# A change to a kernel

A Trainium2 kernel in Tile. Each change is traced through the code before it is run; then its result is given, and at the end why.

## The inputs

From the reference program:

~~~python
D_MODEL = 1024
BATCH = 1
SEQ = 1024
DEPTH = 1
CHUNK = 64
Q_BLOCK = 128
CONV_WIDTH = D_MODEL // 2
CONV_K = 3
DA_HEADS = 4
DA_HEAD_DIM = 64
DA_V_DIM = 2 * DA_HEAD_DIM
DA_QK_WIDTH = 2 * DA_HEADS * DA_HEAD_DIM
DA_V_WIDTH = DA_HEADS * DA_V_DIM
D_FF = 2816
ROPE_THETA = 10000.0
NORM_EPS = 1e-6
LAMBDA_STD = 0.1
IN_SPLITS = [CONV_WIDTH, CONV_WIDTH, CONV_WIDTH, DA_QK_WIDTH, DA_QK_WIDTH, DA_V_WIDTH, D_MODEL, D_MODEL]
IN_WIDTH = sum(IN_SPLITS)
kernel_name = "hybrid_conv_diffattn_macaron_block"
_drawn_inputs = setup_inputs
def setup_inputs(seed: int = 0) -> dict:
    key = jax.random.key(seed)
    ks = jax.random.split(key, 24)
    f32 = jnp.float32
    def w(k, shape, fan_in):
        return jax.random.normal(k, shape, f32) * (fan_in ** -0.5)
    def gain(k, shape):
        return 1.0 + 0.02 * jax.random.normal(k, shape, f32)
    L = DEPTH
    return {
        "x": jax.random.normal(ks[0], (BATCH, SEQ, D_MODEL), f32),
        "norm_ffn1": gain(ks[1], (L, D_MODEL)),
        "ffn1_gate": w(ks[2], (L, D_MODEL, D_FF), D_MODEL),
        "ffn1_up": w(ks[3], (L, D_MODEL, D_FF), D_MODEL),
        "ffn1_down": w(ks[4], (L, D_FF, D_MODEL), D_FF),
        "norm_mix": gain(ks[5], (L, D_MODEL)),
        "w_in": w(ks[6], (L, D_MODEL, IN_WIDTH), D_MODEL),
        "b_gate": 0.01 * jax.random.normal(ks[7], (L, 2 * D_MODEL), f32),
        "conv_w": w(ks[8], (L, CONV_K, CONV_WIDTH), CONV_K),
        "w_conv_out": w(ks[9], (L, CONV_WIDTH, D_MODEL), CONV_WIDTH),
        "lambda_q1": LAMBDA_STD * jax.random.normal(ks[10], (L, DA_HEAD_DIM), f32),
        "lambda_k1": LAMBDA_STD * jax.random.normal(ks[11], (L, DA_HEAD_DIM), f32),
        "lambda_q2": LAMBDA_STD * jax.random.normal(ks[12], (L, DA_HEAD_DIM), f32),
        "lambda_k2": LAMBDA_STD * jax.random.normal(ks[13], (L, DA_HEAD_DIM), f32),
        "subln_g": gain(ks[14], (L, DA_V_DIM)),
        "w_attn_out": w(ks[15], (L, DA_V_WIDTH, D_MODEL), DA_V_WIDTH),
        "w_o": w(ks[16], (L, D_MODEL, D_MODEL), D_MODEL),
        "norm_ffn2": gain(ks[17], (L, D_MODEL)),
        "ffn2_gate": w(ks[18], (L, D_MODEL, D_FF), D_MODEL),
        "ffn2_up": w(ks[19], (L, D_MODEL, D_FF), D_MODEL),
        "ffn2_down": w(ks[20], (L, D_FF, D_MODEL), D_FF),
        "norm_final": gain(ks[21], (D_MODEL,)),
    }
def setup_inputs(seed=0):
    import zlib
    import numpy as np
    out = dict(_drawn_inputs(seed))
    spreads = {}
    factors = {'norm_ffn1': 4.77,
     'b_gate': 26.346,
     'lambda_q1': 200.0,
     'subln_g': 41.768,
     'norm_ffn2': 21.657,
     'norm_final': 20.915,
     'lambda_q2': 43.28,
     'lambda_k2': 8.0}
    for name, (base, spread) in spreads.items():
        noise = np.random.default_rng([zlib.crc32(name.encode()), seed]).standard_normal(out[name].shape)
        drawn = base * np.exp(spread * noise) if base else spread * noise
        out[name] = __import__('jax').numpy.asarray(drawn.astype(out[name].dtype))
    for name, factor in factors.items():
        out[name] = (out[name] * factor).astype(out[name].dtype)
    return out
~~~

## The kernel

This version passes the check below. Parts that the changes do not touch are left out, as marked.

~~~python
import math
from collections import deque
from contextlib import ExitStack
import numpy as np
import concourse.bass as bass
import concourse.tile as tile
from concourse import mybir
from concourse._compat import with_exitstack
from concourse.masks import make_identity
F32 = mybir.dt.float32
F32R = mybir.dt.float32r
AF = mybir.ActivationFunctionType
ALU = mybir.AluOpType
AX = mybir.AxisListType
P = 128
SEQ = 1024
TH = 512
D = 1024
DFF = 2816
NFP = DFF // 256
NWP = 20
EPS = 1e-6
HEADS = 4
LAM_INIT = 0.8 - 0.6 * math.exp(-0.3 * 0)
NEG_BIG = -1.5e38
C_G1, C_GM, C_G2, C_GF = 0, 8, 16, 24
C_BG = 32
C_CW = 48
C_SUB = 60
C_N = 61
SCHEME = {
    1: (((0, 0, 1), (1, 1, 1)), ((0, 0, 1), (1, 1, 1)), ((0, 0, 1), (1, 1, 1))),
    2: (((1, 0, 1), (1, 1, 1)), ((0, 0, 1),), ((1, 0, 1), (1, 1, -1))),
    3: (((0, 0, 1),), ((0, 1, 1), (1, 1, -1)), ((0, 1, 1), (1, 1, 1))),
    4: (((1, 1, 1),), ((1, 0, 1), (0, 0, -1)), ((0, 0, 1), (1, 0, 1))),
    5: (((0, 0, 1), (0, 1, 1)), ((1, 1, 1),), ((0, 0, -1), (0, 1, 1))),
    6: (((1, 0, 1), (0, 0, -1)), ((0, 0, 1), (0, 1, 1)), ((1, 1, 1),)),
    7: (((0, 1, 1), (1, 1, -1)), ((1, 0, 1), (1, 1, 1)), ((0, 0, 1),)),
}
SCHEME[8] = ((), ((1, 0, 1),), ())
SCHEME[9] = ((), ((0, 1, 1),), ())
PLAIN = {(0, 0): 2, (1, 0): 8, (0, 1): 9, (1, 1): 5}
ORDER_PAIR = (2, 4, 5, 3, 1, 7, 6)
ORDER_RES = (5, 3, 1, 7, 4, 2, 6)
class Blocks:
    def __init__(self, k, nk):
        self.k, self.nk = k, nk
        self.q = [[None, None], [None, None]]
        self.made = {}
        self.left = {}
    def tiles(self, i):
        k = self.k
        if i not in self.made:
            self.made[i] = (k.t("Q", [P, self.nk, TH], F32R), k.t("Q", [P, self.nk, TH], F32R))
        hi, lo = self.made[i]
        def one(c):
            k.combo(SCHEME[i][1], lambda kk, t: self.q[kk][t][:, c, :], hi[:, c], lo[:, c], k.b_hi_act, k.b_lo_pool, "b")
        return [lambda c=c: one(c) for c in range(self.nk)]
    def plan(self, i):
        if i in self.left or i in self.made:
            return
        self.left[i] = deque()
        def first():
            self.left[i].extend(self.tiles(i))
        self.left[i].append(None)
        def step():
            l = self.left[i]
            if not l:
                return
            if l[0] is None:
                l.popleft()
                first()
            l.popleft()()
        for _ in range(self.nk):
            self.k.bg.append(step)
        self.step = step
    def get(self, i):
        if i not in self.left and i not in self.made:
            self.plan(i)
        l = self.left[i]
        if l and l[0] is None:
            l.popleft()
            l.extend(self.tiles(i))
        while l:
            l.popleft()()
        return self.made[i]
class K:
    BUFS = {"Q": 18, "A": 4, "F": 4, "C": 10, "Sa": 2, "Sb": 2}
    AHEAD = 4
    BG = 4
    HP = 400
    add_pool = 0.75
    lo_pool = 0.25
    b_lo_pool = 0.25
    b_hi_act = 0.85
    def __init__(self, ctx, tc, io):
        self.tc = tc
        self.nc = tc.nc
        self.io = io
        self.n = 0
        ep = lambda **kw: ctx.enter_context(tc.tile_pool(**kw))
        self.sb = ep(name="sb", bufs=1)
        self.psum = ep(name="psum", bufs=1, space=bass.MemoryType.PSUM)
        self.dram = ep(name="dram", bufs=1, space=bass.MemoryType.DRAM)
        self.acc = {}
        self.queue = deque()
        self.bg = deque()
        self.rot = self.na = 0
        self.half = None
    def t(self, tag, shape, dtype=F32, bufs=None):
        self.n += 1
        return self.sb.tile(shape, dtype, tag=tag, name=f"{tag}_{self.n}", bufs=bufs or self.BUFS.get(tag, 1))
    def C(self, dtype=F32):
        return self.t("C", [P, TH], dtype)
    PS_BUFS = {"ps": 2, "sc": 2, "ot": 1, "at": 1}
    def ps(self, tag="ps"):
        self.n += 1
        w = SEQ if tag == "sc" else TH
        return self.psum.tile([P, w], F32, tag=tag, name=f"{tag}_{self.n}", bufs=self.PS_BUFS[tag])
    def psd(self):
        kind = ("ps", "sc", "half", "at", "ot", "sc", "half", "ps")[self.rot % 8]
        self.rot += 1
        if kind == "half":
            return self.half
        r = self.ps(kind)
        if kind == "sc":
            self.half = r[:, TH:]
            return r[:, :TH]
        return r
    def dt(self, name, shape):
        return self.dram.tile(shape, F32, tag=name, name=name)
    def submit(self, prep, run):
        self.queue.append((run, prep()))
        if len(self.queue) > self.AHEAD:
            self.step()
    def step(self):
        run, a = self.queue.popleft()
        run(a)
    def flush(self):
        while self.queue:
            self.step()
        self.rot, self.half = 0, None
    def background(self, n=None):
        for _ in range(min(len(self.bg), n or self.BG)):
            self.bg.popleft()()
    def share(self, key, frac):
        a = self.acc.get(key, 0.0) + frac
        hit = a >= 1.0 - 1e-9
        self.acc[key] = a - 1.0 if hit else a
        return hit
    def tt(self, out, a, b, op, pool=0.0, key="tt"):
        e = self.nc.gpsimd if self.share(key, pool) else self.nc.vector
        e.tensor_tensor(out, a, b, op)
    def split(self, src, hi, lo, hi_act=1.0, lo_pool=0.0, key="s"):
        if self.share(key + "h", hi_act):
            self.nc.scalar.copy(hi, src)
        else:
            self.nc.vector.tensor_copy(hi, src)
        self.tt(lo, src, hi.bitcast(F32), ALU.subtract, lo_pool, key + "l")
    def combo(self, terms, get, hi, lo, hi_act, lo_pool, key):
        a = get(terms[0][0], terms[0][1])
        if len(terms) == 2:
            b = get(terms[1][0], terms[1][1])
            s = self.t("S" + key, [P, TH])
            n = 1
            for d in a.shape[1:]:
                n *= d
            s = s[:, :n]
            if len(a.shape) == 3:
                s = s.rearrange("p (a b) -> p a b", b=a.shape[2])
            self.tt(s, a, b, ALU.add if terms[1][2] > 0 else ALU.subtract, self.add_pool, "add")
            a = s
        self.split(a, hi, lo, hi_act, lo_pool, key)
    def make_a(self, i, get, nk):
        self.na += 1
        o = self.t("AF"[self.na % 2], [P, 2, nk, P], F32R)
        self.combo(SCHEME[i][0], get, o[:, 0], o[:, 1], 1.0, self.lo_pool, "a")
        return o
    def mm3(self, ps, a, b, nk):
        hi, lo = b
        mm = self.nc.tensor.matmul
        for k in range(nk):
            mm(ps, a[:, 0, k], hi[:, k], start=k == 0, stop=False)
            mm(ps, a[:, 0, k], lo[:, k], start=False, stop=False)
            mm(ps, a[:, 1, k], hi[:, k], start=False, stop=k == nk - 1)
    def load_raw(self, src):
        r = self.t("Q", [P, 2, 8, P])
        self.nc.sync.dma_start(r, src)
        return r
    def pair_jobs(self, raw, B, done, order=ORDER_PAIR):
        nc = self.nc
        left, C = {}, {}
        for i in order:
            for (o, t, s) in SCHEME[i][2]:
                left[o, t] = left.get((o, t), 0) + 1
        def job(n, i):
            def prep():
                return self.make_a(i, lambda o, k: raw[:, o, 4 * k : 4 * k + 4, :], 4)
            def run(a):
                b = B.get(i)
                ps = self.psd()
                self.mm3(ps, a, b, 4)
                if n + 1 < len(order):
                    B.plan(order[n + 1])
                self.background()
                for (o, t, s) in SCHEME[i][2]:
                    if (o, t) not in C:
                        C[o, t] = self.C()
                        if s > 0:
                            nc.scalar.copy(C[o, t], ps)
                        else:
                            nc.scalar.mul(C[o, t], ps, -1.0)
                    else:
                        nc.vector.tensor_tensor(C[o, t], C[o, t], ps, ALU.add if s > 0 else ALU.subtract)
                    left[o, t] -= 1
                    if left[o, t] == 0:
                        done(o, t, C[o, t])
            return prep, run
        return [job(n, i) for n, i in enumerate(order)]
    def plain_jobs(self, raws, B, dones):
        made, acc = {}, {}
        def job(x, o, t, n, kk):
            def prep():
                if t == 0:
                    self.na += 1
                    a = made[x, o, kk] = self.t("AF"[self.na % 2], [P, 2, 4, P], F32R)
                    self.split(raws[x][:, o, 4 * kk : 4 * kk + 4, :], a[:, 0], a[:, 1], 1.0, self.lo_pool, "a")
                return made[x, o, kk]
            def run(a):
                hi, lo = B.get(PLAIN[kk, t])
                if n == 0:
                    acc[x, o, t] = self.psd()
                ps = acc[x, o, t]
                mm = self.nc.tensor.matmul
                for q in range(4):
                    mm(ps, a[:, 0, q], hi[:, q], start=n == q == 0, stop=False)
                    mm(ps, a[:, 0, q], lo[:, q], start=False, stop=False)
                    mm(ps, a[:, 1, q], hi[:, q], start=False, stop=n == 1 and q == 3)
                self.background()
                if n == 1:
# ... lines 241 to 245 left out
    def two(self, a, b, first):
        if first:
            return [a[0], b[0], a[1], b[1]] + a[2:] + b[2:]
        return [x for ab in zip(a, b) for x in ab]
    def res_chunk(self, B, Wq, h, nk, scale, done=None, pre=None):
# ... lines 251 to 255 left out
        def job(n, i, j):
            def prep():
                if n == 0 and j == 0:
                    B.get(i)
                if j == 0 and n + 1 < 7:
                    B.plan(ORDER_RES[n + 1])
                return self.make_a(i, lambda o, k: Wq[o][k][:, :nk, j * P : (j + 1) * P], nk)
            def run(a):
                b = B.get(i)
                ps = self.psd()
                self.mm3(ps, a, b, nk)
                self.background(2 if done is None else None)
                for (o, t, s) in SCHEME[i][2]:
                    hs = h[o][t][:, j, :]
                    nc.vector.scalar_tensor_tensor(hs, ps, scale * s, hs, ALU.mult, ALU.add)
                    if done is not None and last[o, t] == i:
                        done(o, t, j)
            return prep, run
        for n, i in enumerate(ORDER_RES):
            if n == 4 and pre is not None:
                pre()
            for j in range(4):
                self.submit(*job(n, i, j))
    def rstd(self, ps, n, width, light=False):
        nc = self.nc
        y = self.C()[:, :width]
        v = self.C()[:, :width]
        nc.scalar.activation(y, ps, AF.Abs_reciprocal_sqrt, bias=self.eps, scale=1.0 / n)
        nc.vector.tensor_scalar(v, ps, 0.5 / n, 0.5 * EPS, ALU.mult, ALU.add)
        a = self.C()[:, :width]
        if light:
            nc.scalar.activation(a, y, AF.Square)
            nc.gpsimd.tensor_tensor(v, a, v, ALU.mult)
        else:
            nc.vector.tensor_tensor(a, y, y, ALU.mult)
            nc.vector.tensor_tensor(v, a, v, ALU.mult)
        nc.vector.scalar_tensor_tensor(a, v, -1.5, y, ALU.add, ALU.mult)
        return a
    def setup(self):
        nc = self.nc
        self.cst = self.t("cst", [P, C_N])
        nc.sync.dma_start(self.cst, self.io["consts"])
        self.ones = self.t("ones", [P, P])
        nc.vector.memset(self.ones, 1.0)
        self.eps = self.t("eps", [P, 1])
        nc.vector.memset(self.eps, EPS)
        self.ng = self.t("ng", [P, 32])
        nc.vector.tensor_scalar(self.ng, self.cst[:, 0:32], -1.0, None, ALU.mult)
    def ffn_loads(self, wg, wu):
        return [self.load_raw(wg[0]), self.load_raw(wu[0])]
    def ffn_in(self, raws, B, wg, wu, gd, j0=0):
        nc = self.nc
        for j in range(j0, NFP):
            rg, ru = raws
            G = {}
            def gate_done(o, t, c, G=G):
                G[o, t] = c
                nc.scalar.activation(c, c, AF.Silu)
            def up_done(o, t, c, G=G, j=j):
                g = G[o, t]
                self.tt(g, g, c, ALU.mult, 0.75, "gu")
                nc.sync.dma_start(gd[o][t][:, j, :], g)
            if j == 0:
                jobs = self.plain_jobs((rg, ru), B, (gate_done, up_done))
            else:
                jobs = self.two(self.pair_jobs(rg, B, gate_done), self.pair_jobs(ru, B, up_done), False)
            for n, (p, r) in enumerate(jobs):
                if n == 2 and j + 1 < NFP:
                    raws = [self.load_raw(wg[j + 1]), self.load_raw(wu[j + 1])]
                self.submit(p, r)
    OUT = 0.25, 0.25, 0.75, 0.85
    CH = ((0, 3), (3, 7), (7, 11))
    def ffn_out(self, hsrc, gd, wd, done, pre=None):
# ... lines 329 to 332 left out
        for c, (j0, j1) in enumerate(self.CH):
            nk = j1 - j0
            B = Blocks(self, nk)
# ... lines 336 to 349 left out
            if c == len(self.CH) - 1:
                done.h = h
                self.res_chunk(B, Wq, h, nk, 0.5, done, pre)
            else:
                self.res_chunk(B, Wq, h, nk, 0.5)
        self.lo_pool, self.b_lo_pool, self.add_pool, self.b_hi_act = normal
    def load_h(self, src):
        h = [[None, None], [None, None]]
        for t in range(2):
            for o in range(2):
                h[o][t] = self.t("Q", [P, 4, TH])
                self.nc.sync.dma_start(h[o][t], src[o][t])
        return h
class Finish:
    def __init__(self, k, gcol, spill):
        self.k, self.gcol, self.spill = k, gcol, spill
        self.h = None
        self.st, self.cnt = {}, {0: 0, 1: 0}
        self.B = Blocks(k, 4)
    def __call__(self, o, t, j):
        k, nc = self.k, self.k.nc
        src = self.h[o][t][:, j, :]
        sq = k.C()
        nc.scalar.activation(sq, src, AF.Square)
        if t not in self.st:
            self.st[t] = sq
        else:
            k.tt(self.st[t], self.st[t], sq, ALU.add)
        if self.B.q[o][t] is None:
            self.B.q[o][t] = k.t("Q", [P, 4, TH])
        c = self.gcol + 4 * o + j
        nc.scalar.activation(self.B.q[o][t][:, j, :], src, AF.Copy, scale=k.ng[:, c : c + 1])
        if self.spill is not None and j == 3:
            nc.sync.dma_start(self.spill[o][t], self.h[o][t])
        self.cnt[t] += 1
        if self.cnt[t] == 8:
            k.bg.append(lambda: self.scale(t))
            for a in range(2):
                for b in range(4):
                    k.bg.append(lambda a=a, b=b: self.apply(t, a, b))
            self.after(t)
    def scale(self, t):
        k = self.k
        ps = k.psd()
        with k.tc.high_priority(offset=k.HP):
            k.nc.tensor.matmul(ps, k.ones, self.st[t], start=True, stop=True)
            self.r = k.rstd(ps, D, TH)
    def apply(self, t, a, b):
        u = self.B.q[a][t][:, b, :]
        with self.k.tc.high_priority(offset=self.k.HP):
            self.k.tt(u, u, self.r, ALU.mult, 0.35, "u")
    def after(self, t):
        for i in (2, 8) if t == 0 else (5, 9):
            self.B.plan(i)
class Start:
    def __init__(self, k, x, wg, wu, gd):
        nc = k.nc
        self.k, self.gd = k, gd
        self.h = [[None, None], [None, None]]
        raws = [k.t("Q", [P, 2, 8, P]) for _ in range(2)]
        self.st, self.r, self.s, self.A, self.acc, self.G = {}, {}, {}, {}, {}, {}
        self.B = Blocks(k, 4)
        self.B.q = self.h
        dma = nc.sync.dma_start
        for kk in range(2):
            q = slice(4 * kk, 4 * kk + 4)
            h = self.h[kk][0] = k.t("Q", [P, 4, TH])
            dma(h[:, 0:2], x[kk][0][:, 0:2])
            dma(raws[0][:, 0, q], wg[:, 0, q])
            dma(h[:, 2:4], x[kk][0][:, 2:4])
            dma(raws[0][:, 1, q], wg[:, 1, q])
            for o in range(2):
                dma(raws[1][:, o, q], wu[:, o, q])
            self.s[kk, 0] = k.t("Q", [P, 4, TH], F32R), k.t("Q", [P, 4, TH], F32R)
        for kk in range(2):
            self.h[kk][1] = k.t("Q", [P, 4, TH])
            dma(self.h[kk][1], x[kk][1])
            self.s[kk, 1] = k.t("Q", [P, 4, TH], F32R), k.t("Q", [P, 4, TH], F32R)
        self.raws = raws
    WARM = 20
    def gain(self, o, j, neg=False):
        c = C_G1 + 4 * o + j
        return (self.k.ng if neg else self.k.cst)[:, c : c + 1]
    def operand(self, o, t, js):
        nc = self.k.nc
        hi, lo = self.s[o, t]
        for j in js:
            src = self.h[o][t][:, j]
            nc.scalar.activation(hi[:, j], src, AF.Copy, scale=self.gain(o, j))
            nc.vector.scalar_tensor_tensor(lo[:, j], src, self.gain(o, j), hi[:, j].bitcast(F32), ALU.mult, ALU.subtract)
    def squares(self, o, t, pool):
        k, nc = self.k, self.k.nc
        for j in range(4):
            sq = k.C()
            nc.scalar.activation(sq, self.h[o][t][:, j], AF.Square)
            if t not in self.st:
                self.st[t] = sq
            else:
                k.tt(self.st[t], self.st[t], sq, ALU.add, pool, "st")
    def norm(self, t):
        k, nc = self.k, self.k.nc
        ps = k.psd()
        nc.tensor.matmul(ps, k.ones, self.st[t], start=True, stop=True)
        self.r[t] = k.rstd(ps, D, TH)
    def apply(self, t, o):
        for j in range(4):
            u = self.h[o][t][:, j]
            self.k.nc.vector.scalar_tensor_tensor(u, u, self.gain(o, j, True), self.r[t], ALU.mult, ALU.mult)
    def weights(self, x, o, kk):
        k = self.k
        k.na += 1
        a = self.A[x, o, kk] = k.t("AF"[k.na % 2], [P, 2, 4, P], F32R)
        k.split(self.raws[x][:, o, 4 * kk : 4 * kk + 4, :], a[:, 0], a[:, 1], 1.0, 0.5, "pa")
    def mm(self, x, o, t, kk):
        k = self.k
        if kk == 0:
            self.acc[x, o] = k.psd()
        ps, a, (hi, lo) = self.acc[x, o], self.A[x, o, kk], self.s[kk, t]
        for q in range(4):
            for n, (y, z) in enumerate(((0, hi), (0, lo), (1, hi))):
                k.nc.tensor.matmul(ps, a[:, y, q], z[:, q], start=kk == q == n == 0, stop=kk == 1 and q == 3 and n == 2)
    def ev(self, x, o, t):
        k, nc = self.k, self.k.nc
        c = k.C()
        nc.vector.scalar_tensor_tensor(c, self.acc.pop((x, o)), -1.0, self.r[t], ALU.mult, ALU.mult)
        if x == 0:
            nc.scalar.activation(c, c, AF.Silu)
            self.G[o, t] = c
        else:
            g = self.G[o, t]
            k.tt(g, g, c, ALU.mult, 1.0, "gu")
            nc.sync.dma_start(self.gd[o][t][:, 0, :], g)
    def run(self, load):
        k = self.k
        XO = [(0, 0), (0, 1), (1, 0), (1, 1)]
        B = self.B.get
        warm = k.psd()
        for _ in range(self.WARM):
            k.nc.tensor.matmul(warm[:, :P], k.ones, k.ones, start=True, stop=True)
        self.operand(0, 0, (0, 1))
        self.weights(0, 0, 0)
        self.operand(0, 0, (2, 3))
        self.mm(0, 0, 0, 0)
        for x, o in XO[1:]:
            self.weights(x, o, 0)
            self.mm(x, o, 0, 0)
        self.squares(0, 0, 0.25)
        self.operand(1, 0, range(4))
        for o in range(2):
            self.weights(0, o, 1)
        self.mm(0, 0, 0, 1)
        self.squares(1, 0, 0.0)
        for o in range(2):
            self.weights(1, o, 1)
        self.operand(0, 1, range(4))
        self.squares(0, 1, 0.25)
        self.norm(0)
        self.mm(0, 1, 0, 1)
        self.operand(1, 1, range(4))
        self.squares(1, 1, 0.25)
        raws = load()
        self.mm(1, 0, 0, 1)
        self.ev(0, 0, 0)
        self.ev(0, 1, 0)
        self.mm(1, 1, 0, 1)
        self.ev(1, 0, 0)
        self.ev(1, 1, 0)
        for x, o in XO[:2]:
            self.mm(x, o, 1, 0)
        self.apply(0, 0)
        self.norm(1)
        for x, o in XO[2:]:
            self.mm(x, o, 1, 0)
        B(2)
        self.apply(0, 1)
        self.mm(*XO[0], 1, 1)
        B(4)
        for x, o in XO[1:]:
            self.mm(x, o, 1, 1)
        self.apply(1, 1)
        for x, o in XO:
            self.ev(x, o, 1)
        self.apply(1, 0)
        self.B.plan(5)
        return raws
class FinishMix(Finish):
    def __init__(self, k, gcol, spill):
        super().__init__(k, gcol, spill)
        self.ud = {x: k.dt(f"ud{x[0]}{x[1]}", [P, 4, TH]) for x in ((0, 1), (1, 0))}
    def apply(self, t, a, b):
        super().apply(t, a, b)
        if a != t:
            self.k.nc.sync.dma_start(self.ud[a, t][:, b, :], self.B.q[a][t][:, b, :])
class FinishOut(Finish):
    def apply(self, t, a, b):
        super().apply(t, a, b)
        self.k.nc.sync.dma_start(self.k.io["out"][a, t, :, b, :], self.B.q[a][t][:, b, :])
    def after(self, t):
        pass
class Mixer:
    def __init__(self, k):
        self.k = k
        d = k.dt
        self.qk = {(w, p): d(f"qk{w}{p}", [4, 64, SEQ]) for w in "qk" for p in range(2)}
        self.vd = [d(f"vd{h}", [P, SEQ]) for h in range(HEADS)]
        self.yd = [[d(f"yd{a}{t}", [P, 2, TH]) for t in range(2)] for a in range(2)]
        self.od = [[d(f"od{a}{t}", [P, 2, TH]) for t in range(2)] for a in range(2)]
        self.gd = [[d(f"gd{w}{j}", [P, 4, TH]) for j in range(4)] for w in range(2)]
        self.zd = [d(f"zd{j}", [P, SEQ]) for j in range(4)]
    def constants(self):
        k, nc = self.k, self.k.nc
        self.ident = k.t("ident", [P, P])
        make_identity(nc, self.ident)
        mm = k.C()
        nc.gpsimd.memset(mm[:, 0:192], 0.0)
        nc.gpsimd.memset(mm[0:1, 0:64], 1.0)
        nc.gpsimd.memset(mm[0:1, 128:192], NEG_BIG)
        self.mask = k.t("msk", [P, 192], F32R)
        nc.vector.tensor_copy(self.mask, mm[:, 0:192])
# ... lines 569 to 581 left out
    def rope_done(self, which, p):
        k, nc = self.k, self.k.nc
        X = {}
# ... lines 585 to 603 left out
    def v_done(self, p):
        def done(o, t, c):
            self.k.nc.sync.dma_start(self.vd[2 * p + o][:, t * TH : (t + 1) * TH], c)
        return done
    def conv_done(self, j):
        k, nc = self.k, self.k.nc
        X, Z = {}, {}
# ... lines 611 to 628 left out
    def bg_done(self, jp):
        k, nc = self.k, self.k.nc
        def done(o, t, c):
            zc = k.C()
            nc.sync.dma_start(zc, self.zd[2 * jp + o][:, t * TH : (t + 1) * TH])
            k.tt(c, c, zc, ALU.mult, 1.0, "bg")
            nc.sync.dma_start(self.yd[jp][t][:, o, :], c)
        return done
    def gate_bias(self, w, j, o):
        c = C_BG + 8 * w + j + 4 * o
        return self.k.cst[:, c : c + 1]
    def gate_done(self, w, j):
        k, nc = self.k, self.k.nc
        def done(o, t, c):
            if w == 0:
                nc.scalar.activation(c, c, AF.Sigmoid, bias=self.gate_bias(w, j, o))
            nc.sync.dma_start(self.gd[w][j][:, 2 * o + t, :], c)
        return done
    PAIRS = ([("k", 0), ("q", 0), ("v", 0), ("k", 1), ("q", 1), ("v", 1)]
             + [("c", 0), ("c", 1), ("b", 0), ("c", 2), ("c", 3), ("b", 1)]
             + [("g", 0, j) for j in range(4)] + [("g", 1, j) for j in range(4)])
    def loads(self):
        k = self.k
        r = [k.load_raw(k.io["w_in"][0]), k.load_raw(k.io["w_in"][1])]
        self.cs = k.t("Q", [P, 2, SEQ])
        k.nc.sync.dma_start(self.cs, k.io["rope"])
        return r
    def done(self, idx):
        pr = self.PAIRS[idx]
        return {"k": lambda: self.rope_done("k", pr[1]), "q": lambda: self.rope_done("q", pr[1]),
                "v": lambda: self.v_done(pr[1]), "c": lambda: self.conv_done(pr[1]),
                "b": lambda: self.bg_done(pr[1]), "g": lambda: self.gate_done(pr[1], pr[2])}[pr[0]]()
    def head(self, h):
# ... lines 662 to 666 left out
        for s in range(2):
            kds = []
            for a in range(2):
                kd = k.C()
                for r in range(2):
                    nc.sync.dma_start(kd[64 * r : 64 * r + 64, :], self.qk["k", p][c0 + s][:, a * TH : (a + 1) * TH])
                kds.append(kd)
            yield
            for a, kd in enumerate(kds):
# ... lines 676 to 680 left out
        for a in range(2):
            vraws.append(k.C())
            nc.sync.dma_start(vraws[a], self.vd[h][:, a * TH : (a + 1) * TH])
        yield
        for a, vraw in enumerate(vraws):
            tp = k.ps("at")
            for b in range(4):
                nc.tensor.transpose(tp[:, b * P : (b + 1) * P], vraw[:, b * P : (b + 1) * P], self.ident)
            src = tp.rearrange("p (b n) -> p b n", n=P)
            k.split(src, v[:, 0, 4 * a : 4 * a + 4], v[:, 1, 4 * a : 4 * a + 4], 1.0, 0.0, "v")
            yield
    def load_q(self, h, qp):
        k, nc = self.k, self.k.nc
        p, c0 = h // 2, 2 * (h % 2)
        qraw = k.t("C", [P, 2, 256])
        for r in range(2):
            nc.sync.dma_start(qraw[64 * r : 64 * r + 64], self.qk["q", p][c0 : c0 + 2, :, qp * 256 : (qp + 1) * 256].rearrange("s f n -> f s n"))
        qs = self.qs[h, qp] = k.t("A", [P, 2, 2, 256], F32R)
        yield
        nc.scalar.copy(qs[:, 0], qraw)
        nc.gpsimd.tensor_tensor(qs[:, 1], qraw, qs[:, 0].bitcast(F32), ALU.subtract)
    def score(self, h, qp, qb, s):
        k, nc = self.k, self.k.nc
        qs, kst = self.qs[h, qp], self.kv[h][0]
        n = (2 * qp + qb + 1) * P
        sc = k.ps("sc")
        for a in range(0, n, TH):
            w = min(TH, n - a)
            for hl in range(2):
                nc.tensor.matmul(sc[:, a : a + w], qs[:, hl, s, qb * P : (qb + 1) * P], kst[:, s, a : a + w],
                                 start=hl == 0, stop=hl == 1 and a + w < n)
        nc.tensor.matmul(sc[:, n - 64 : n], self.mask[:, 0:128], self.mask[:, 128:192], start=False, stop=True)
        self.sc[h, qp, qb, s] = sc[:, :n]
    def peak(self, h, qp, qb, s):
        k, nc = self.k, self.k.nc
        sc = self.sc[h, qp, qb, s]
        if s == 0:
            self.e[h, qp, qb] = k.t("Q", [P, 2, SEQ]), k.t("sm", [P, 8], bufs=4)
        sm = self.e[h, qp, qb][1]
        nc.vector.tensor_reduce(sm[:, s : s + 1], sc, AX.X, ALU.max)
    def expo(self, h, qp, qb, s):
        k, nc = self.k, self.k.nc
        sc = self.sc.pop((h, qp, qb, s))
        e, sm = self.e[h, qp, qb]
        nc.scalar.mul(sm[:, 2 + s : 3 + s], sm[:, s : s + 1], -0.125)
        nc.scalar.activation(e[:, s, : sc.shape[1]], sc, AF.Exp, bias=sm[:, 2 + s : 3 + s], scale=0.125, accum_out=sm[:, 4 + s : 5 + s])
    def combine(self, h, qp, qb):
        k, nc = self.k, self.k.nc
        e, sm = self.e[h, qp, qb]
        n = (2 * qp + qb + 1) * P
        nc.vector.reciprocal(sm[:, 6:8], sm[:, 4:6])
        nc.vector.tensor_tensor(sm[:, 7:8], sm[:, 7:8], self.nlam, ALU.mult)
        nc.gpsimd.tensor_scalar(e[:, 0, :n], e[:, 0, :n], sm[:, 6:7], 1.0, ALU.mult, ALU.mult)
        nc.vector.scalar_tensor_tensor(e[:, 0, :n], e[:, 1, :n], sm[:, 7:8], e[:, 0, :n], ALU.mult, ALU.add)
    def turn(self, h, qp, i):
        k, nc = self.k, self.k.nc
        if i > qp:
            return
        tp = k.ps("at").rearrange("p (b q n) -> p b q n", b=2, q=2)
        for b in range(2):
            for qb in range(2):
                if not (i == qp and b == 1 and qb == 0):
                    e = self.e[h, qp, qb][0]
                    nc.tensor.transpose(tp[:, b, qb], e[:, 0, (2 * i + b) * P : (2 * i + b + 1) * P], self.ident)
        self.tp[h, qp, i] = tp
    def turned(self, h, qp, i):
# ... lines 747 to 749 left out
        tp = self.tp.pop((h, qp, i))
        at = self.at[h, qp, i] = k.t("A", [P, 2, 2, 2, P], F32R)
        if i == qp:
            for b in range(2):
                k.split(tp[:, b, b:], at[:, 0, b, b:], at[:, 1, b, b:], 1.0, 0.0, "at")
            for qb in range(2):
                self.e.pop((h, qp, qb))
        else:
            k.split(tp, at[:, 0], at[:, 1], 1.0, 0.0, "at")
    def av(self, h, qp, i):
        k, nc = self.k, self.k.nc
        if i > qp:
            return
        at = self.at.pop((h, qp, i))
        v = self.kv[h][1]
        if i == 0:
            self.ot[h, qp] = k.ps("ot")[:, :256]
        ot = self.ot[h, qp]
        for b in range(2):
            f = 1 if i == qp and b == 1 else 0
            for m, (x, y) in enumerate(((0, 0), (0, 1), (1, 0))):
                nc.tensor.matmul(ot[:, f * P :], v[:, x, 2 * i + b], at[:, y, b, f:].rearrange("p q n -> p (q n)"),
                                 start=i == 0 and b == 0 and m == 0, stop=i == qp and b == 1 and m == 2)
    def result(self, h, qp):
        k, nc = self.k, self.k.nc
        osb = k.C()[:, :256]
        nc.scalar.activation(osb, self.ot.pop((h, qp)), AF.Copy)
        q0 = (qp % 2) * 256
        nc.sync.dma_start(self.od[h // 2][qp // 2][:, h % 2, q0 : q0 + 256], osb)
    def attend(self, fill, late):
        self.tp, self.at, self.ot = {}, {}, {}
        units = [(h, qp) for h in range(HEADS) for qp in (range(4) if h % 2 == 0 else range(3, -1, -1))]
        for _ in self.head(0):
            pass
# ... lines 784 to 788 left out
        for n in range(len(units) + 2):
            u = units[n] if n < len(units) else None
            p = units[n - 1] if 0 < n <= len(units) else None
            on = lambda f, x, *a: f(*x, *a) if x is not None else None
            ql = self.load_q(*units[n + 1]) if n + 1 < len(units) else empty
            if n % 4 == 1 and n // 4 + 1 < HEADS:
                nxt = self.head(n // 4 + 1)
            next(nxt, None)
# ... lines 797 to 819 left out
            on(self.expo, u, 1, 0)
            if p is not None and p[1] > 0:
                self.av(*p, 0)
            fill()
# ... lines 824 to 829 left out
            on(self.expo, u, 1, 1)
            if p is not None and p[1] > 1:
                self.av(*p, 1)
            fill()
            on(self.turn, p, 3)
            on(self.turned, p, 3)
            if p is not None and p[1] > 2:
                self.av(*p, 2)
            on(self.combine, u, 1)
# ... lines 839 to 842 left out
    def plain(self, idxs, f):
        k, nc = self.k, self.k.nc
        H = {(0, 0): f.B.get(2), (1, 1): f.B.get(5)}
# ... lines 846 to 854 left out
        def weights(i, o):
            if i not in raw:
                raw[i] = k.load_raw(k.io["w_in"][i])
            r = []
            for kk in range(2):
                a = k.t("F", [P, 2, 4, P], F32R)
                k.split(raw[i][:, o, 4 * kk : 4 * kk + 4, :], a[:, 0], a[:, 1], 1.0, 0.5, "pw")
                r.append(a)
            return r
        ws = weights(*todo[0])
        yield
        late = None
        for n, (i, o) in enumerate(todo):
            a = ws
            _, w, j = self.PAIRS[i]
            for t in range(2):
                ps = k.ps()
                c = 0
                for kk in range(2) if t == 0 else (1, 0):
                    hi, lo = H[kk, t]
                    for q in range(4):
                        for x, y in ((0, hi), (0, lo), (1, hi)):
                            nc.tensor.matmul(ps, a[kk][:, x, q], y[:, q], start=c == 0, stop=c == 23)
                            c += 1
                        if q == 1 and late is not None:
                            late()
                            late = None
                        if q % 2:
                            yield
                def late(ps=ps, o=o, t=t, w=w, j=j):
                    g = k.C()
                    nc.scalar.copy(g, ps)
                    nc.sync.dma_start(self.gd[w][j][:, 2 * o + t, :], g)
                if t == 0 and n + 1 < len(todo):
                    ws = weights(*todo[n + 1])
                if t == 1 and o == 0 and i + 1 in idxs:
                    raw[i + 1] = k.load_raw(k.io["w_in"][i + 1])
        late()
    def split_y(self, src):
        k = self.k
        r = k.t("Q", [P, 2, 2, TH], F32R)
        for j in range(2):
            k.split(src[:, j], r[:, 0, j], r[:, 1, j], 0.7, 0.4, "y")
        return r
    def merge(self, w, yq, wsrc, m):
        k, nc = self.k, self.k.nc
        def weights(j, o):
            raw = k.t("C", [P, 4, P])
            nc.sync.dma_start(raw, wsrc[j][:, o])
            a = k.t("F", [P, 2, 4, P], F32R)
            k.split(raw, a[:, 0], a[:, 1], 1.0, 0.5, "ma")
            return a
        def gates(j, o, t):
            g = k.C()
            nc.sync.dma_start(g, self.gd[w][j][:, 2 * o + t, :])
            if w == 1:
                nc.scalar.activation(g, g, AF.Sigmoid, bias=self.gate_bias(w, j, o))
            return g
        todo = [(j, o) for j in range(4) for o in range(2)]
        G = 2
        ws = {x: weights(*x) for x in todo[:G]}
        for n in range(0, len(todo), G):
            for t in range(2):
                for i, (j, o) in enumerate(todo[n : n + G]):
                    g = gates(j, o, t)
                    a = ws[j, o] if t == 0 else ws.pop((j, o))
                    ps = k.ps()
                    c = 0
                    for kk in range(4):
                        if c == 6:
                            yield
                        b = yq[kk // 2][t]
                        for x, y in ((0, 0), (0, 1), (1, 0)):
                            nc.tensor.matmul(ps, a[:, x, kk], b[:, y, kk % 2], start=c == 0, stop=c == 11)
                            c += 1
                    if t == 1 and n + G < len(todo):
                        ws[todo[n + G + i]] = weights(*todo[n + G + i])
                    ms = m[o][t][:, j]
                    if w == 0:
                        nc.scalar.copy(ms, ps)
                        nc.gpsimd.tensor_tensor(ms, ms, g, ALU.mult)
                    else:
                        nc.vector.tensor_tensor(g, ps, g, ALU.mult)
                        k.tt(ms, ms, g, ALU.add, 0.5, "ms")
                    yield
    NPLAIN = 4
    def run(self, raws, f, load_h, done, pre):
        k, nc, io = self.k, self.k.nc, self.k.io
        B = f.B
        self.kv, self.qs, self.e, self.sc = {}, {}, {}, {}
        raws = list(raws)
        ns = NWP - self.NPLAIN
        def project(jobs):
            for n, (p, r) in enumerate(jobs):
                if n == 2 and len(raws) < ns:
                    raws.append(k.load_raw(io["w_in"][len(raws)]))
                k.submit(p, r)
        project(k.plain_jobs(raws[:2], B, [self.done(0), self.done(1)]))
        for idx in range(2, ns):
            project(k.pair_jobs(raws[idx], B, self.done(idx)))
        k.flush()
        ET = mybir.EngineType
        with k.tc.manual_schedule(engines={ET.PE, ET.DVE, ET.Activation, ET.Pool}):
            m = [[k.t("Q", [P, 4, TH]) for t in range(2)] for a_ in range(2)]
            yq = [[None, None], [None, None]]
            def values():
                for t in range(2):
                    for a in range(2):
                        yq[a][t] = k.t("Q", [P, 2, 2, TH], F32R)
                        y = [k.C(), k.C()]
                        for j in range(2):
                            nc.sync.dma_start(y[j], self.yd[a][t][:, j])
                        yield
                        for j in range(2):
                            k.split(y[j], yq[a][t][:, 0, j], yq[a][t][:, 1, j], 1.0, 1.0, "y")
            oq = [[None, None], [None, None]]
            def normed():
                for t in (1, 0):
                    ys, pss = {}, {}
                    for a in range(2):
                        oq[a][t] = k.t("Q", [P, 2, 2, TH], F32R)
                        for j in range(2):
                            ys[a, j] = k.C()
                            nc.sync.dma_start(ys[a, j], self.od[a][t][:, j])
                    yield
                    for x, y in ys.items():
                        sq = k.C()
                        nc.scalar.activation(sq, y, AF.Square)
                        pss[x] = k.psd()
                        nc.tensor.matmul(pss[x], k.ones, sq, start=True, stop=True)
                        yield
                    for (a, j), y in ys.items():
                        r = k.rstd(pss[a, j], P, TH, True)
                        nc.vector.scalar_tensor_tensor(y, y, self.gsub, r, ALU.mult, ALU.mult)
                        k.split(y, oq[a][t][:, 0, j], oq[a][t][:, 1, j], 1.0, 0.0, "oq")
                        yield
            def filling():
                yield from self.plain(range(ns, NWP), f)
                for _ in late:
                    pass
                yield from self.merge(0, yq, io["w_conv_out"], m)
            late = values()
            fill = filling()
            next(fill)
            self.attend(lambda: next(fill, None), late)
        k.rot, k.half = 0, None
        for _ in normed():
            next(fill, None)
            next(fill, None)
        for _ in fill:
            pass
        for _ in self.merge(1, oq, io["w_attn_out"], m):
            pass
        W = [[None, None], [None, None]]
        for o in range(2):
            for kk in range(2):
                W[o][kk] = k.t("Q", [P, 4, TH])
                nc.sync.dma_start(W[o][kk], io["w_o"][kk, o])
        done.h = load_h()
        Bm = Blocks(k, 4)
        Bm.q = m
        k.res_chunk(Bm, W, done.h, 4, 1.0, done, pre)
@with_exitstack
def block_kernel(ctx, tc, io):
    k = K(ctx, tc, io)
    quads = lambda name: [[k.dt(f"{name}{o}{t}", [P, 4, TH]) for t in range(2)] for o in range(2)]
    gquads = lambda name: [[k.dt(f"{name}{o}{t}", [P, NFP, TH]) for t in range(2)] for o in range(2)]
    h1d, h2d = quads("h1d"), quads("h2d")
    g1d, g2d = gquads("g1d"), gquads("g2d")
    xq = [[io["x"][o, t] for t in range(2)] for o in range(2)]
    raws = {}
    k.setup()
    ET = mybir.EngineType
    with tc.manual_schedule(engines={ET.PE, ET.DVE, ET.Activation, ET.Pool}):
        f = Start(k, xq, io["ffn1_gate"][0], io["ffn1_up"][0], g1d)
        r = f.run(lambda: [k.load_raw(io[n][1]) for n in ("ffn1_gate", "ffn1_up")])
    k.ffn_in(r, f.B, io["ffn1_gate"], io["ffn1_up"], g1d, 1)
    f = FinishMix(k, C_GM, h1d)
    mix = Mixer(k)
    mix.constants()
    k.ffn_out(xq, g1d, io["ffn1_down"], f, lambda: raws.update(m=mix.loads()))
    f2 = Finish(k, C_G2, h2d)
    mix.run(raws["m"], f, lambda: k.load_h(h1d), f2,
            lambda: raws.update(f2=k.ffn_loads(io["ffn2_gate"], io["ffn2_up"])))
    k.ffn_in(raws["f2"], f2.B, io["ffn2_gate"], io["ffn2_up"], g2d)
    f = FinishOut(k, C_GF, None)
    k.ffn_out(h2d, g2d, io["ffn2_down"], f)
    k.flush()
    k.background(100)
def _pairs(w, cols):
    kt = w.shape[0] // P
    a = w.reshape(kt, P, -1, P)[:, :, cols]
    a = a.reshape(kt, P, len(cols) // 2, 2, P)
    return np.ascontiguousarray(a.transpose(2, 1, 3, 0, 4))
def _quads(w):
    kt = w.shape[0] // P
    a = w.reshape(2, kt // 2, P, 2, TH)
    return np.ascontiguousarray(a.transpose(0, 3, 2, 1, 4))
def _cols(v):
    return v.reshape(-1, P).T
def _rope():
    p = (10000.0 ** (np.arange(0, 64, 2) / 64.0)).astype(np.float32)
    inv = np.float32(1.0) / p
    ang = (np.arange(SEQ, dtype=np.float32)[:, None] * inv[None, :]).astype(np.float64)
    cos, sin = np.cos(ang).astype(np.float32), np.sin(ang).astype(np.float32)
    return np.stack([np.tile(cos.T, (4, 1)), np.tile(sin.T, (4, 1))], axis=1)
def _w_in(w):
    c = {"xc": 0, "bg": 512, "cg": 1024, "q": 1536, "k": 2048, "v": 2560, "gc": 3072, "ga": 4096}
    tiles = []
    for kind, *r in Mixer.PAIRS:
        if kind in "kq":
            for half in range(2):
                tiles.append(np.concatenate([c[kind] + (4 * r[0] + i) * 64 + 32 * half + np.arange(32) for i in range(4)]))
        elif kind == "v":
            tiles += [c["v"] + (2 * r[0] + o) * P + np.arange(P) for o in range(2)]
        elif kind == "c":
            tiles += [c[n] + r[0] * P + np.arange(P) for n in ("xc", "cg")]
        elif kind == "b":
            tiles += [c["bg"] + (2 * r[0] + o) * P + np.arange(P) for o in range(2)]
        else:
            tiles += [c["gc" if r[0] == 0 else "ga"] + (r[1] + 4 * o) * P + np.arange(P) for o in range(2)]
    return _pairs(w[:, np.concatenate(tiles)], list(range(2 * NWP)))
def kernel(**inputs):
    import concourse.bacc as bacc
    from concourse.bass_utils import run_bass_kernel_spmd
    i = {n: np.asarray(a) for n, a in inputs.items()}
    seq = list(range(DFF // P))
    far = [0, 4, 1, 5, 2, 6, 3, 7]
    def down(w):
        return _quads(w.reshape(NFP, 2, P, D).transpose(1, 0, 2, 3).reshape(DFF, D))
# ... lines 1085 to 1107 left out
    io = {n: nc.dram_tensor(f"in_{n}", a.shape, F32, kind="ExternalInput").ap() for n, a in arrays.items()}
    io["out"] = nc.dram_tensor("out_0", (2, 2, P, 4, TH), F32, kind="ExternalOutput").ap()
    with tile.TileContext(nc, schedule_with_timeline_sim=True) as tc:
        block_kernel(tc, io)
    r = run_bass_kernel_spmd(nc, [{f"in_{n}": a for n, a in arrays.items()}], core_ids=[0])
# ... lines 1113 to 1116 left out
~~~

## The check

Each version is built for the chip and then run in the instruction-level simulator with its race detector on. The run must end, and the outputs must be finite and agree with the reference within bounds. A version can fail by a data race, a semaphore race, a deadlock, NaN or inf, wrong values, a read of memory that it has not written, or a refusal by the build. The simulator fills memory that was never written with NaN and refuses most reads of bytes that still belong to an earlier tile. Tile gives a tile its slot at its first write; tiles of one tag take their slots in the order in which the code first writes them, while other ready work may be reordered; a deadlock over slots is found when the kernel is built.

## Change 1, to the kernel above

~~~diff
--- before.py
+++ after.py
@@ -106,7 +106,7 @@
         self.queue = deque()
         self.bg = deque()
         self.rot = self.na = 0
-        self.half = None
+        self.halves = deque()
     def t(self, tag, shape, dtype=F32, bufs=None):
         self.n += 1
         return self.sb.tile(shape, dtype, tag=tag, name=f"{tag}_{self.n}", bufs=bufs or self.BUFS.get(tag, 1))
@@ -118,13 +118,13 @@
         w = SEQ if tag == "sc" else TH
         return self.psum.tile([P, w], F32, tag=tag, name=f"{tag}_{self.n}", bufs=self.PS_BUFS[tag])
     def psd(self):
-        kind = ("ps", "sc", "half", "at", "ot", "sc", "half", "ps")[self.rot % 8]
+        kind = ("sc", "ps", "sc", "at", "half", "ot", "half", "ps")[self.rot % 8]
         self.rot += 1
         if kind == "half":
-            return self.half
+            return self.halves.popleft()
         r = self.ps(kind)
         if kind == "sc":
-            self.half = r[:, TH:]
+            self.halves.append(r[:, TH:])
             return r[:, :TH]
         return r
     def dt(self, name, shape):
@@ -139,7 +139,7 @@
     def flush(self):
         while self.queue:
             self.step()
-        self.rot, self.half = 0, None
+        self.rot, self.halves = 0, deque()
     def background(self, n=None):
         for _ in range(min(len(self.bg), n or self.BG)):
             self.bg.popleft()()
@@ -997,7 +997,7 @@
             fill = filling()
             next(fill)
             self.attend(lambda: next(fill, None), late)
-        k.rot, k.half = 0, None
+        k.rot, k.halves = 0, deque()
         for _ in normed():
             next(fill, None)
             next(fill, None)
~~~

### Trace

1. The diff, hunk by hunk.
 - `__init__`: the single `self.half` becomes a deque `self.halves`.
 - `psd`: the 8-step rotation becomes sc, ps, sc, at, half, ot, half, ps. A "half" pops the oldest saved `r[:, TH:]`, and each "sc" appends one. The PSUM tags are ps (2 slots), sc (2 slots of two banks), ot (1) and at (1).
 - `flush`: clears the deque together with `rot`.
 - `Mixer.run`: the same reset before `normed()`.

2. Names and space. `self.half` was used in `__init__`, `psd`, `flush` and the reset in `Mixer.run`, and all four are changed. `PS_BUFS` is unchanged: 2 + 2*2 + 1 + 1 = 8 banks, exactly the eight the Trainium skill gives (PSUM page). Each half is [P, 512] fp32, one full 2 KiB bank, so a `start=True` in it clears no other accumulator's bits.

3. Can the deque be popped empty? Calls 0 and 2 append; calls 4 and 6 pop. Per period that is two in and two out, FIFO. Call 8 appends before call 12 pops. A reset sets `rot` to 0 with an empty deque, and call 0 is "sc" again. No IndexError arises, and no half is handed out twice.

4. Slot lifetimes in a steady run. The sc tile of call 0 is used until call 4, and that of call 2 until call 6. Call 8 needs the first of these slots, call 10 the second. In `pair_jobs` each result is drained in the same `run`, so calls 4 and 6 have finished their work in code order before calls 8 and 10. That closes for short-lived results. The open question is accumulators that stay alive over several calls.

5. `Start.run` holds such accumulators. `setup` makes no `psd` call, so `rot` starts at 0:
 - call 0, sc tile S0: `warm`
 - call 1, ps: acc(0,0), t=0
 - call 2, sc tile S1, low half: acc(0,1), t=0
 - call 3, at: acc(1,0), t=0
 - call 4, half of S0: acc(1,1), t=0
 - call 5, ot: `norm(0)`
 All t=0 accumulators are read by `ev` before any t=1 matmul is written. The kk=1 calls take no new tile, because of `if kk == 0`.

6. The t=1 part, with kk=0:
 - call 6, half of S1: acc(0,0)
 - call 7, second ps slot: acc(0,1)
 - call 8, sc tile S2: `norm(1)`
 - call 9, ps: acc(1,0). It reuses call 1's slot, already read by `ev(0,0,0)`.
 - call 10, sc tile S3: acc(1,1)
 S2 takes S0's slot, whose last reader `ev(1,1,0)` is earlier in the code. That is fine.

7. Which slot can S3 take? Only two exist.
 - S1 holds acc(0,0) of t=1 in its upper half. That is completed by `self.mm(*XO[0], 1, 1)` and read by `ev(0,0,1)`, both written after S3's first matmul `mm(1,1,1,0)`.
 - S2 has been read by `rstd`, but its upper half is still in the deque. Call 11 is at and call 12 pops S2's half. Nothing after call 10 in `Start.run` calls `psd`, so call 12 belongs to `ffn_in`, even later. A tile is released only after all its accessors, so S2 is not free either.

8. Could the S1 wait be satisfied by reordering? `block_kernel` runs `Start` inside `tc.manual_schedule(engines={ET.PE, ET.DVE, ET.Activation, ET.Pool})`, whose name and engine set indicate that PE keeps the written order. Then PE stands at the first matmul of `mm(1,1,1,0)` waiting for S1's release. That needs `ev(0,0,1)` on DVE, which needs `mm(0,0,1,1)`, queued behind it on PE. The cycle is closed, with no dependence on timing.

9. Does the same count find a cycle in the old rotation? There acc(0,0) and acc(0,1) of t=0 shared the tile of call 1, `norm(0)` took sc at call 5, and t=1 acc(0,0) took its half at call 6. Calls 7 and 8 were ps. Call 9 was the third sc tile and reused call 1's slot, already drained; call 10 was its half. Only two sc tiles were live, so no cycle. The difference is real.

10. Other places. `normed()` takes calls 0 to 3 for t=1 and 4 to 7 for t=0, each drained by `rstd` in its round; call 4's and 6's halves belong to still-held sc tiles, and no third sc is requested there. `plain_jobs` is partly left out, so its order of accumulators is not judged.

11. Weighing. No race or wrong accumulation is found in the halves. The slot cycle at call 10 is met first, in `Start.run`, and follows from the written PE order. The forecast is a deadlock over the sc slots, reported while the kernel is built.

Verdict before the run: it deadlocks (chance of passing: 4 in 100).

### Result

The version deadlocked.

~~~text
DeadlockException: Deadlock detected!
Tile sc_63_419 (needed by I-420, InstMatmult from kernel.py::470) is waiting for a slot of tag 'sc' of pool 'psum' (bufs=2); all of that tag's slots are held by sc_23_165, sc_58_396.
Tile Sa_111_688 (needed by I-689, InstTensorTensor from kernel.py::153) is waiting for a slot of tag 'Sa' of pool 'sb' (bufs=2); all of that tag's slots are held by Sa_101_649, Sa_90_578.
Tile A_89_577 (needed by I-580, InstTensorCopy from kernel.py::156) is waiting for a slot of tag 'A' of pool 'sb' (bufs=4); all of that tag's slots are held by A_26_194, A_32_231, A_38_261, A_83_552.
Tile ps_102_653 (needed by I-654, InstMatmult from kernel.py::183) is waiting for a slot of tag 'ps' of pool 'psum' (bufs=2); all of that tag's slots are held by ps_57_379, ps_62_406.
Tile F_100_648 (needed by I-651, InstTensorCopy from kernel.py::156) is waiting for a slot of tag 'F' of pool 'sb' (bufs=4); all of that tag's slots are held by F_31_228, F_37_258, F_84_555, F_93_598.
If the tiles on a line above must be live at the same time, raise bufs= for their tag or give some of them another tag.
  line 1110, in kernel: with tile.TileContext(nc, schedule_with_timeline_sim=True) as tc:
~~~

## Trying a fix

Steps 7 and 8 found this: sc_63 is S3, refused because sc_23 (S1) and sc_58 (S2) hold both slots. The half of S1 comes too late in the rotation. A repair must hand out both halves earlier; reordering `kind` also widens the reuse distance for every other caller.

~~~diff
--- before.py
+++ after.py
@@ -119,5 +119,5 @@
         return self.psum.tile([P, w], F32, tag=tag, name=f"{tag}_{self.n}", bufs=self.PS_BUFS[tag])
     def psd(self):
-        kind = ("sc", "ps", "sc", "at", "half", "ot", "half", "ps")[self.rot % 8]
+        kind = ("sc", "ps", "sc", "half", "half", "at", "ot", "ps")[self.rot % 8]
         self.rot += 1
         if kind == "half":
~~~

In `Start.run`, halves now serve calls 3 and 4, both t=0 accumulators; t=1 takes ot, ps, ps and sc. Calls 8 and 10 therefore reuse sc tiles whose readers precede them. The deque still gets two and gives two per period. The risk is `plain_jobs`, partly left out, with `scale` taking a tile between its accumulators; a half is now at least five calls before the reuse of its slot, against four, which makes a second cycle unlikely. Chance of passing: 88 in 100.

The patched version passed the check.

The run confirms that the build and the check pass with the new order; the patched version was not run on a chip. The patch cures the fault for the check and keeps the deque. It gives up distance between a tile and its half: three and two calls, against four. "widens the reuse distance for every other caller" is too broad: only the `sc` slots gain, and `normed()` reuses none. "A repair must hand out both halves earlier" is too strict as well: in `Start.run`, giving S1's half to call 5 (`norm(0)`) and leaving S0's at call 4 would also have both drained before calls 8 and 10. `plain_jobs`, partly left out, was only judged likely.

## Why change 1 failed

The deciding rule is Tile's: a slot is held until its tile's last accessor is done, and an upper half still to be handed out counts through its later use. The check does not state this rule, but both holders in the message fit it. That PE keeps the written order is likely, read from `tc.manual_schedule`. Before the change the third `sc` tile fell on a slot already drained.

On a chip. The build stops while the instructions are being ordered, so no program exists and nothing reaches a chip.

The trace in hindsight. The forecast was right. Step 7 decided it, resting on the call tables of steps 5 and 6, and these hold. Step 8 rested on a reading of `manual_schedule` taken from its name and engine set; the result fits that reading but does not print the rule. Step 10 left `plain_jobs` unjudged because lines are left out. The patched version passed with the deque kept and only the order of the rotation changed, so handing out halves from a FIFO was not itself the fault.

To carry over. When a change to a rotation lengthens the life of tiles that share a tag's slots, list for each new tile which accumulators and unpopped halves still hold the slots. Where the engine order is fixed by hand, check that at least one slot's holder has its last use, halves included, written before the new tile's first write.
